# A change to a kernel

A Trainium2 kernel in Tile for eight cores. Each change is traced through the code before it is run; then its result is given, and at the end why.

## The inputs

From the reference program:

~~~python
D_MODEL = 1024
BATCH = 1
SEQ = 2048
DEPTH = 1
DEC_BATCH = 1
DEC_SEQ = 512
PAST_LEN = 128
HEAD_DIM = 64
A_HEADS = 8
A_WIDTH = A_HEADS * HEAD_DIM
B_HEADS = 4
B_QK_WIDTH = 2 * B_HEADS * HEAD_DIM
B_WIDTH = B_HEADS * 2 * HEAD_DIM
D_MIX = A_WIDTH + B_WIDTH
IN_SPLITS = (A_WIDTH, A_WIDTH, A_WIDTH, A_WIDTH, B_QK_WIDTH, B_QK_WIDTH, B_WIDTH, B_WIDTH)
D_IN_PROJ = A_WIDTH * 4 + B_QK_WIDTH * 2 + B_WIDTH * 2
DILATED_PATTERNS = ((128, 1), (512, 4), (2048, 16))
BAND_BLOCK = 64
DENSE_Q_BLOCK = 128
ROPE_THETA = 500000.0
ROPE_DIM = HEAD_DIM // 4
NORM_EPS = 1e-6
MASK_VALUE = -1e30
kernel_name = "hybrid_dilated_diff_encoder"
_drawn_inputs = setup_float32
def setup_float32(seed: int = 0) -> dict:
    key = jax.random.key(0)
    ks = jax.random.split(key, 16)
    f32 = jnp.float32
    return {
        "x_prompt": jax.random.normal(ks[0], (BATCH, SEQ, D_MODEL), f32),
        "x_sample": jax.random.normal(ks[1], (DEC_BATCH, DEC_SEQ, D_MODEL), f32),
        "c_prompt": jax.random.normal(ks[2], (BATCH, D_MODEL), f32),
        "c_sample": jax.random.normal(ks[3], (DEC_BATCH, D_MODEL), f32),
        "w_in": jax.random.normal(ks[4], (DEPTH, D_MODEL, D_IN_PROJ), f32) * D_MODEL ** -0.5,
        "w_out": jax.random.normal(ks[5], (DEPTH, D_MIX, D_MODEL), f32) * D_MIX ** -0.5,
        "g_pre": 1.0 + 0.02 * jax.random.normal(ks[6], (DEPTH, D_MODEL), f32),
        "g_post": 1.0 + 0.02 * jax.random.normal(ks[7], (DEPTH, D_MODEL), f32),
        "w_ada": jax.random.normal(ks[8], (DEPTH, D_MODEL, 3 * D_MODEL), f32) * (0.5 * D_MODEL ** -0.5),
        "b_ada": 0.01 * jax.random.normal(ks[9], (DEPTH, 3 * D_MODEL), f32),
        "lam_q1": 0.1 * jax.random.normal(ks[10], (DEPTH, HEAD_DIM), f32),
        "lam_k1": 0.1 * jax.random.normal(ks[11], (DEPTH, HEAD_DIM), f32),
        "lam_q2": 0.1 * jax.random.normal(ks[12], (DEPTH, HEAD_DIM), f32),
        "lam_k2": 0.1 * jax.random.normal(ks[13], (DEPTH, HEAD_DIM), f32),
        "g_sub": 1.0 + 0.02 * jax.random.normal(ks[14], (DEPTH, 2 * HEAD_DIM), f32),
    }
def setup_float32(seed=0):
    import zlib
    import numpy as np
    out = dict(_drawn_inputs(seed))
    spreads = {}
    factors = {'g_pre': 6.734,
     'g_post': 8.0,
     'b_ada': 3.918,
     'lam_q1': 8.0,
     'lam_q2': 3.569,
     'g_sub': 8.0}
    for name, (base, spread) in spreads.items():
        noise = np.random.default_rng([zlib.crc32(name.encode()), seed]).standard_normal(out[name].shape)
        drawn = base * np.exp(spread * noise) if base else spread * noise
        out[name] = __import__('jax').numpy.asarray(drawn.astype(out[name].dtype))
    for name, factor in factors.items():
        out[name] = (out[name] * factor).astype(out[name].dtype)
    return out
def setup_inputs():
    return {k: jnp.asarray(v).astype(jnp.bfloat16) for k, v in setup_float32(0).items()}
~~~

## The kernel

This version passes the check below. Parts that the changes do not touch are left out, as marked.

~~~python
import math
import numpy as np
import concourse.bass as bass
import concourse.tile as tile
from concourse import mybir
F32 = mybir.dt.float32
BF = mybir.dt.bfloat16
HF = mybir.dt.float16
ALU = mybir.AluOpType
ACT = mybir.ActivationFunctionType
AX = mybir.AxisListType
GROUP = [list(range(8))]
# ... lines 13 to 16 left out
PADDED = SO + 512 + 64
# ... lines 18 to 51 left out
    same = (c - n) % 4 == 0
# ... lines 53 to 59 left out
class Order:
    def __init__(self, **slots):
        self.free = dict.fromkeys(("PE", "A", "V", "P", "Y"), 0.0)
        self.ev, self.held = {}, {}
        self.slots = {k: [0.0] * n for k, n in slots.items()}
        self.threads = []
    def add(self, gen, pen=0.0):
# ... lines 67 to 109 left out
def kernel(tc, ins, outs):
    nc = tc.nc
    V, S, G, T, Y = nc.vector, nc.scalar, nc.gpsimd, nc.tensor, nc.sync
    lam_init = 0.8 - 0.6 * math.exp(0.0)
    import contextlib
    with contextlib.ExitStack() as st:
        P1 = st.enter_context(tc.tile_pool(name="const", bufs=1))
        W2 = st.enter_context(tc.tile_pool(name="work", bufs=2))
        PB = st.enter_context(tc.tile_pool(name="psb", bufs=2, space=bass.MemoryType.PSUM))
        PX = st.enter_context(tc.tile_pool(name="psx", bufs=2, space=bass.MemoryType.PSUM))
        PS = st.enter_context(tc.tile_pool(name="pss", bufs=2, space=bass.MemoryType.PSUM))
# ... lines 121 to 123 left out
        DR = st.enter_context(tc.tile_pool(name="dr", bufs=1, space=bass.MemoryType.DRAM))
        st.enter_context(nc.allow_non_contiguous_dma(reason="small strided loads"))
        pid = nc.partition_id()
        xp, xs = ins["x_prompt"], ins["x_sample"]
        start = contextlib.ExitStack()
        start.enter_context(tc.manual_schedule())
        idf = P1.tile([128, 128], F32, name="idf")
# ... lines 131 to 140 stand in the diff
        S.dma_start(crow[0:8, :], ins["c_prompt"][0].rearrange("(k p) -> k p", p=128))
        S.dma_start(crow[8:16, :], ins["c_sample"][0].rearrange("(k p) -> k p", p=128))
        wada = PE_.tile([128, 8, 384], BF, name="wada", tag="wh")
        Y.dma_start(wada[:], ins["w_ada"][0].rearrange("(k p) c -> p k c", p=128))
        xo = PE_.tile([128, 3, D], BF, name="xo", tag="xv")
# ... lines 146 to 152 left out
        Y.dma_start(bada[:], ins["b_ada"][0:1, :].to_broadcast([2, 384]))
        gpre = PE_.tile([8, 128], BF, name="gpre")
        Y.dma_start(gpre[:], ins["g_pre"][0].rearrange("(k p) -> k p", p=128))
        Y.dma_start(xo[0:64, 1, :], xrow(2))
        Y.dma_start(xo[64:128, 1, :], xrow(3))
        w_r = ins["w_in"][0].rearrange("(k p) c -> p k c", p=128)
        wv = P1.tile([128, 8, D], BF, name="wv", tag="wgv")
# ... lines 160 to 165 stand in the diff
        vrecv = P1.tile([128, 8, 3, 194], BF, name="vrecv")
        recv0 = P1.tile([128, 8, 192], HF, name="recv0")
        recv1 = P1.tile([128, 8, 192], HF, name="recv1")
        recv2 = P1.tile([64, 8, 192], HF, name="recv2")
        hb_f = hallb[:].rearrange("p s k t -> p s (k t)")
        ha_f = halla[:].rearrange("p s k t -> p s (k t)")
        vr_f = vrecv[:].rearrange("p r t f -> p r (t f)")
# ... lines 173 to 178 left out
        open_block(6, [modall[:], hb_f, ha_f, vr_f, recv0[:]])
        def send(out_t, in_t, **pattern):
            rs, c = sems.pop(0), cc
            inc = c.remote_dma_broadcast_einops(out_t, in_t, remote_sem=rs, **pattern)
# ... lines 183 to 188 stand in the diff
        S.activation(cth[:], crow[:], ACT.Tanh, scale=0.5)
        csil = P1.tile([16, 128], HF, name="csil")
        V.scalar_tensor_tensor(csil[:], cth[:], 1.0, crow[:], op0=ALU.add, op1=ALU.mult)
        ps = PS.tile([128, 16], HF, name="ps", tag="sm")
        T.transpose(ps[:], csil[:], idh[0:16, 0:16])
        cT = P1.tile([128, 16], HF, name="cT")
        V.tensor_copy(cT[:], ps[:])
        psm = PS.tile([2, 384], F32, name="psm", tag="sm")
        for k in range(8):
            T.matmul(psm[:], cT[:, k::8], wada[:, k, :], start=(k == 0), stop=(k == 7))
        mod = P1.tile([2, 384], F32, name="mod")
        xn = PE_.tile([128, 3, D], HF, name="xn")
        pts = {}
        def own_norm(j):
# ... lines 203 to 205 left out
            S.activation(junk[0:r, :], xo[0:r, j, :], ACT.Square, accum_out=ss[0:r, :])
            V.tensor_scalar(ss[0:r, :], ss[0:r, :], 1.0 / D, EPS, op0=ALU.mult, op1=ALU.add)
            G.tensor_tensor(ss[0:r, :], ss[0:r, :], mhalf[0:r, 0:1], op=ALU.pow)
            V.tensor_scalar(xn[0:r, j, :], xo[0:r, j, :], ss[0:r, :], None, op0=ALU.mult)
            pt = PX.tile([128, 8, 128], HF, name="pt", tag="ex") if j == 1 else PB.tile([128, 8, 128], HF, name="pt", tag="big")
# ... lines 211 to 234 left out
        def own_h(j):
            r = rows[j]
            ht, off, sq = dst[j]
            for k in range(8):
                if j == 2:
                    S.activation(ht[:, k, off:off + r], pts[j][:, k, 0:r], ACT.Identity,
                                 bias=modT[:, sq, k:k + 1], scale=sc[:, sq, k:k + 1])
                else:
                    V.tensor_scalar(ht[:, k, off:off + r], pts[j][:, k, 0:r], sc[:, sq, k:k + 1],
                                    modT[:, sq, k:k + 1], op0=ALU.mult, op1=ALU.add)
# ... lines 245 to 247 left out
        for j, seg in enumerate((0, 512, 2048, 2560)):
            Y.dma_start(wq[:, :, 64 * j:64 * j + 64], w_r[:, :, bass.ds(pid * 64 + seg, 64)])
# ... lines 250 to 257 left out
        vsend = PE_.tile([128, 8, 3, 194], BF, name="vsend", tag="xv")
        G.memset(vsend[64:128, :, 2, :], 0.0)
        G.memset(vsend[:, :, :, 64:65], 1.0)
        G.memset(vsend[:, :, :, 193:194], 1.0)
        own_h(2)
# ... lines 263 to 268 stand in the diff
        upKA = P1.tile([128, PADDED], HF, name="upKA")
        lowQB = P1.tile([128, 2560], HF, name="lowQB")
        lowKB = P1.tile([128, 2560], HF, name="lowKB")
        upQB = P1.tile([128, 2560], HF, name="upQB")
        upKB = P1.tile([128, 2560], HF, name="upKB")
        zer = P1.tile([128, 5, 65], BF, name="zer")
        G.memset(zer[:], 0.0)
        for a, b in ((0, PO), (PO + 2048, SO), (SO + 512, PADDED)):
            G.memset(lowKA[:, a:b], 0.0)
        G.memset(lowKA[64:128, SO:SO + 512], 1.0)
        G.memset(lowKA[64:128, PO:PO + 2048], 1.0)
        G.memset(lowQA[64:128, :], 0.0)
        G.memset(lowQB[64:128, :], 0.0)
        G.memset(lowKB[64:128, :], 1.0)
        vd = DR.tile([PADDED, 65], BF, name="vd")
        Y.dma_start(vd[0:PO, :].rearrange("(a p) d -> p a d", p=128), zer[:, 0:2, :])
        Y.dma_start(vd[PO + 2048:PO + 2048 + 256, :].rearrange("(a p) d -> p a d", p=128), zer[:, 0:2, :])
        Y.dma_start(vd[PO + 2048 + 256:SO, :], zer[0:64, 0, :])
        Y.dma_start(vd[SO + 512:PADDED, :], zer[0:64, 0, :])
        vsd = DR.tile([512, 129], BF, name="vsd")
# ... lines 289 to 295 stand in the diff
            return dict(emit=emit, st=st, **kw)
        def th_vown():
            for j in (0, 2, 1):
                for n in range(2):
                    def emit(j=j, n=n):
                        r = rows[j]
                        ht, off, sq = dst[j]
                        pv = PB.tile([128, 512], F32, name="pv", tag="big")
                        for k in range(8):
                            T.matmul(pv[0:r], ht[:, k, off:off + r], wv[:, k, 512 * n:512 * n + 512],
                                     start=(k == 0), stop=(k == 7))
                        if n == 0:
                            S.copy(vsend[0:r, :, j, 0:64], pv[0:r].rearrange("p (h e) -> p h e", h=8))
                        else:
                            vb = pv[0:r].rearrange("p (h e) -> p h e", h=4)
                            V.tensor_copy(vsend[0:r, 0::2, j, 65:193], vb)
                            S.copy(vsend[0:r, 1::2, j, 65:193], vb)
                    yield unit(emit, [("PE", 2.1), ("A", .5)] if n == 0 else [("PE", 2.1), ("V", .6), ("A", .5)],
                               deps=["hTa" if j == 1 else "hTb", "wv%d" % n], slot="big",
                               sets={"vown": 0.0} if (j, n) == (1, 1) else {})
            def emit():
                send(vr_f, vsend[:].rearrange("p r t f -> p r (t f)"), rearrange="R P S F -> S P R F")()
            yield unit(emit, [("P", .1)], deps=["vown"], sets={"vrecv": 9.0})
        hS = PE_.tile([128, 8, 512], HF, name="hS", tag="wh")
# ... lines 320 to 326 left out
        def th_mm():
            for g in (4, 0, 1, 2, 3):
                for h in range(2):
                    def emit(g=g, h=h):
                        if h == 0:
                            qks[g] = WE.tile([128, 4, 256], HF, name="qk", bufs=3)
# ... lines 333 to 340 left out
                    yield unit(emit, [("PE", 2.1), ("A", .5)], slot="ex", hold=[("qk", "qk%d" % g)] if h == 0 else [],
                               deps=["wq", "hS" if g == 4 else ("hallb" if g < 2 else "halla")],
                               sets={"mm%d" % g: 0.0} if h else {})
        def th_tr():
            for g in (4, 0, 1, 2, 3):
                def rope(g=g):
# ... lines 347 to 352 left out
                    G.tensor_tensor(t2[:, :, :, 0:8], x[:, :, :, 8:16], cs[:, :, :, 16:24].to_broadcast([128, 4, 4, 8]), op=ALU.mult)
                    G.tensor_tensor(t2[:, :, :, 8:16], x[:, :, :, 0:8], cs[:, :, :, 24:32].to_broadcast([128, 4, 4, 8]), op=ALU.mult)
                    G.tensor_tensor(x[:, :, :, 0:16], t1[:], t2[:], op=ALU.add)
                yield unit(rope, [("P", 2.3)], deps=["mm%d" % g], sets={"rope%d" % g: 0.0})
                def trans(a, g=g):
                    def tokview(tl, off, rows_):
                        if g == 4:
                            return tl[rows_, off + (0 if off else 2048):][:, 0:512]
                        w = tl[rows_, off:off + 2048].rearrange("p (c r i) -> p c r i", c=4, r=8)
                        return w[:, 2 * (g // 2):2 * (g // 2) + 2, 4 * (g % 2):4 * (g % 2) + 4, :]
                    lo, up = slice(0, 64), slice(64, 128)
                    ka = PO if g < 4 else SO
                    lq, uq, lk, uk = ((lowQA, upQA, lowKA, upKA), (lowQB, upQB, lowKB, upKB))[a]
                    tp = PS.tile([128, 4, 128], HF, name="tp", tag="sm")
                    for u in range(4):
                        T.transpose(tp[:, u, :], qks[g][:, u, 128 * a:128 * a + 128], idh[:])
                    def src(rows_, plain):
                        if g == 4 or plain:
                            return tp[rows_].rearrange("p a b -> p (a b)")
                        return tp[rows_].rearrange("p r (h i) -> p h r i", h=2)
                    q_lo, q_up = tokview(lq, 0, lo), tokview(uq, 0, up)
                    if a == 0:
                        k_lo, k_up, plain = tokview(lk, ka, lo), tokview(uk, ka, up), False
                    else:
# ... lines 377 to 383 stand in the diff
                                Y.dma_start(o_[:, hh], i_[:, hh])
# ... lines 385 to 393 stand in the diff
                    for h in range(2):
                        c = PO + 1024 * t + 512 * h
                        Y.dma_start(vd[c:c + 512, :].rearrange("(r i) d -> i r d", i=64),
# ... lines 397 to 430 stand in the diff
                    for k in range(8):
                        T.matmul(pg[:, 0:128], wg[:, k, 128 * f:128 * f + 128], hTa[:, k, :], start=(k == 0), stop=(k == 7))
                    for k in range(8):
                        T.matmul(pg[:, 128:320], wg[:, k, 128 * f:128 * f + 128], hTb[:, k, :], start=(k == 0), stop=(k == 7))
                    th = W2.tile([128, 320], F32, name="th")
                    S.activation(th[:], pg[:], ACT.Tanh, scale=0.5)
                    V.scalar_tensor_tensor(GT[:, f, :], th[:], 1.0, pg[:], op0=ALU.add, op1=ALU.mult)
                    G.tensor_scalar(GT[:, f, :], GT[:, f, :], gs8[:] if f >= 4 else 0.5, None, op0=ALU.mult)
                yield unit(emit, [("PE", 1.35), ("A", .35), ("V", .4), ("P", 1.0)], deps=["wg"], slot="sm",
                           sets={"G": 0.0} if f == 7 else {})
            def emit():
                wo = P1.tile([128, 8, D], BF, name="wo", tag="wgv")
                wo_box.append(wo)
                Y.dma_start(wo[:], ins["w_out"][0].rearrange("(k p) c -> p k c", p=128))
            yield unit(emit, [("Y", .6)], deps=["G"], sets={"wo": 9.0})
        def cols(base, start, n, step):
            a = base + start
# ... lines 448 to 461 left out
        QO = (0, 2048)
        KO = (PO, SO)
        def qsel(tl, seq, kind, d):
            b = d.get("b", 0)
# ... lines 466 to 472 stand in the diff
                lo = 64 if d["b"] == 0 else 0
                hi = 192 if d["b"] == d["L"] - 1 else 256
            return lo, hi
        def dil_max_group(seq, kind, grp):
            w = 256 if kind == "W" else 128
            m = mAs[seq]
            pm = PB.tile([128, 2, 512], F32, name="pm", tag="big")
            for i, d in enumerate(grp):
# ... lines 481 to 484 left out
                T.matmul(pm[:, half, o + lo:o + hi], qsel(q, seq, kind, d),
                         ksel(k, seq, kind, d, start + lo, hi - lo), start=True, stop=True)
            mask = {"W": mW, "F": mF, "H": mH}[kind]
            for i, d in enumerate(grp):
# ... lines 489 to 491 left out
                V.tensor_tensor_reduce(out=jk[:, lo:hi], in0=pm[:, half, o + lo:o + hi], in1=mask[:, lo:hi],
                                       scale=1.0, scalar=-3e38, op0=ALU.add, op1=ALU.max,
                                       accum_out=m[:, d["mi"]:d["mi"] + 1])
        def dil_units(seq, groups, deps):
            for kind, grp in groups:
                yield unit(lambda kind=kind, grp=grp: dil_max_group(seq, kind, grp),
                           [("PE", .5), ("V", 1.35 if kind == "W" else .9)], deps=deps, slot="big")
        def dil_fin(seq):
            n = 4 if seq == 0 else 1
            m = mAs[seq]
            x = {}
            def one():
                x["pr"] = pr = PB.tile([n, 2, 512], F32, name="pr", tag="big")
                for u in range(4):
                    T.matmul(pr[:, 0, 128 * u:128 * u + 128], m[:, u:4 * n:4], nidf[:], start=True, stop=True)
                for r in range(4):
                    T.matmul(pr[:, 1, r::4], m[:, 4 * n + n * r:4 * n + n * r + n], nidf[:], start=True, stop=True)
                if seq == 0:
                    x["p2"] = p2 = PS.tile([n, 512], F32, name="pr2", tag="sm")
                    for i in range(32):
                        T.matmul(p2[:, 16 * i:16 * i + 16], nidf[:, i::32], m[:, 32:48], start=True, stop=True)
                with tc.high_priority():
                    if seq == 0:
                        mm1 = P1.tile([n, 512], F32, name="mm1")
                        V.tensor_copy(mm1[:], pr[:, 0, :])
                        V.tensor_tensor(mm1[:], mm1[:], pr[:, 1, :], op=ALU.min)
                        mh = P1.tile([n, 512], HF, name="mh")
                        V.tensor_tensor(mh[:], mm1[:], p2[:], op=ALU.min)
                        Y.dma_start(lowQA[64:65, 0:2048].rearrange("o (b t) -> o b t", b=4), mh[:])
                    else:
# ... lines 522 to 532 stand in the diff
            for u in range(0, 4, 2 if a == 4 else 1):
                def emit(u=u):
                    q = slice(c0 + 128 * u, c0 + 128 * u + 128)
                    pm = PB.tile([128, 2, 512], F32, name="pm", tag="big")
                    if a == 4:
                        q2 = slice(c0 + 128 * u + 128, c0 + 128 * u + 256)
                        T.matmul(pm[:, 0, :], lowQB[0:64, q], lowKB[0:64, 2048:2560], start=True, stop=True)
                        T.matmul(pm[:, 1, :], upQB[64:128, q2], upKB[64:128, 2048:2560], start=True, stop=True)
                        V.tensor_reduce(ngs[a][:, u:u + 2], pm[:], axis=AX.X, op=ALU.max, negate=True)
                    else:
                        k = 1024 * hh
                        T.matmul(pm[:, 0, :], lowQB[0:64, q], lowKB[0:64, k:k + 512], start=True, stop=True)
                        T.matmul(pm[:, 1, :], upQB[64:128, q], upKB[64:128, k + 512:k + 1024], start=True, stop=True)
                        V.tensor_reduce(mxs[a][:, u, hh:hh + 1], pm[:].rearrange("p a b -> p (a b)"), axis=AX.X, op=ALU.max)
                deps = ["B4"] if a == 4 else ["B%d" % g for g in range(2 * max(hh, a // 2) + 2)]
                yield unit(emit, [("PE", .45), ("V", 1.13)], deps=deps, slot="big")
        def max_fin(a):
            c0 = 512 * a
            def emit():
                if a < 4:
# ... lines 553 to 574 stand in the diff
                yield from max_units(a, 1)
                yield from max_fin(a)
        def th_dil_fin(seq, dep):
            for u in dil_fin(seq):
                u.setdefault("deps", []).append(dep)
                yield u
        od.add(th_vown(), -1.0)
        od.add(th_hs())
        od.add(th_mm(), 0.3)
        od.add(th_tr())
        od.add(th_max(), 0.1)
        od.add(th_dil_fin(1, "dm1"))
        od.add(th_dil_fin(0, "dm0"))
# ... lines 588 to 594 stand in the diff
        WE3 = st.enter_context(tc.tile_pool(name="pework", bufs=6, reuse_waits="tile"))
        WO = st.enter_context(tc.tile_pool(name="owork", bufs=2, reuse_waits="tile"))
        WL = st.enter_context(tc.tile_pool(name="latework", bufs=2, reuse_waits="tile"))
        vd1 = PL.tile([128, 17, 65], BF, name="vd1")
        vd4 = PL.tile([128, 5, 4, 65], BF, name="vd4")
# ... lines 600 to 604 left out
        def th_late():
            def emit():
                Y.dma_start(vd1[:], vd[PO - 64:PO - 64 + 17 * 128, :].rearrange("(c p) d -> p c d", p=128))
                Y.dma_start(vd4[:].rearrange("p c r d -> p c (r d)"),
                            vd[0:2560, :].rearrange("(c i r) d -> i c (r d)", c=5, r=4))
                Y.dma_start(vd16[:].rearrange("p r d -> p (r d)"), vd[PO:PO + 2048, :].rearrange("(j r) d -> j (r d)", r=16))
                Y.dma_start(vs1[:], vd[SO - 64:SO - 64 + 5 * 128, :].rearrange("(c p) d -> p c d", p=128))
                Y.dma_start(vs4[:].rearrange("p r d -> p (r d)"), vd[SO:SO + 512, :].rearrange("(j r) d -> j (r d)", r=4))
                Y.dma_start(vBs[:], vsd[:, :].rearrange("(c p) d -> p c d", p=128))
            yield unit(emit, [("Y", 3.0)], deps=["vd"], sets={"vlate": 4.0, "vBs": 4.0})
            def emit():
                for i, (r, sq) in enumerate(((slice(0, 128), 0), (slice(0, 64), 0), (slice(64, 128), 1))):
# ... lines 617 to 638 left out
        def th_dil(order):
            for a in order:
# ... lines 641 to 674 left out
                for i, (bl, mask, jb, count) in enumerate(pieces):
# ... lines 676 to 681 left out
                    yield unit(emit, [("PE", .6), ("A", .52)] + ([("V", .35)] if count else []), slot="ex",
                               hold=[("pe", "pe%d_%d" % (a, i))], deps=["mrowA%d" % seq], sets={"P%d_%d" % (a, i): 0.0})
# ... lines 684 to 690 left out
                yield unit(emit, [("PE", 1.6), ("A", .5)], slot="sm", deps=["vlate"] + ["P%d_%d" % (a, i) for i in range(len(pieces))],
                           drop=["pe%d_%d" % (a, i) for i in range(len(pieces))], sets={"ob%d" % a: 0.0})
# ... lines 693 to 703 left out
        def th_exp(order):
            for a in order:
# ... lines 706 to 708 left out
                for e in range(2):
                    for kk in range(0, nk, 2):
                        def emit(e=e, kk=kk):
                            if kk == 0:
                                pts_[a, e] = WL.tile([128, 16, 256], BF, name="PT")
# ... lines 714 to 718 left out
                        yield unit(emit, [("PE", .27), ("A", .52)], slot="ex", deps=["mrowB%d" % a],
                                   hold=[("PT", "PT%d%d" % (a, e))] if kk == 0 else [],
                                   sets={"E%d%d" % (a, e): 0.0} if kk == nk - 2 else {})
        def th_av(order):
            for a in order:
                seq = 1 if a == 4 else 0
                nk = 4 if seq else 16
                for e in range(2):
                    for v in range(2):
# ... lines 728 to 738 left out
                        yield unit(emit, [("PE", .068 * nk), ("V", .4), ("A", .28)], slot="sm",
                                   deps=["E%d%d" % (a, e), "vBs" if seq else "vrecv"], drop=["PT%d%d" % (a, e)] if v else [],
                                   sets={"AV%d" % a: 0.0} if e and v else {})
        ogs = []
        def th_x(order):
            for i, a in enumerate(order):
                def emit(i=i, a=a):
                    if i == 2:
                        block.close()
                        ogs.extend(WO.tile([128, 8, D], BF, name="o%d" % j, tag="o") for j in range(2))
                        open_block(5, [recv1[:], recv2[:], ogs[0][:], ogs[1][:]])
                    send(recvs[a], sends[a], rearrange="R P S F -> S P R F")()
                yield unit(emit, [("P", .3)], deps=["AV%d" % a, "D%d" % a], sets={"recv%d" % a: 5.0})
        GCOL = ((128, 192), (0, 256), (64,))
        def th_fin(j, deps):
# ... lines 754 to 756 left out
            def emit():
                x["y"] = y = WF.tile([128, D], BF, name="y")
                G.tensor_copy(y[0:r, 0:512].rearrange("p (h e) -> p h e", h=8), rv[0:r, :, 0:64])
                x["dd"] = dd = WF.tile([128, 4, 128], F32, name="dd")
                V.scalar_tensor_tensor(dd[0:r], rv[0:r, 1::2, 64:192], nlam[0:r], rv[0:r, 0::2, 64:192],
                                       op0=ALU.mult, op1=ALU.add)
                x["sv"] = sv = W2.tile([128, 4], F32, name="sv")
                junk = W2.tile([128, D], BF, name="junk", tag="junk")
                for h in range(4):
# ... lines 766 to 772 stand in the diff
            yield unit(emit, [("V", .65)], deps=["f%d" % j], sets={"fy%d" % j: 0.0})
            def emit():
                x["yT"] = yT = WF.tile([128, 8, 128], BF, name="yT")
                pt = PS.tile([128, 8, 128], BF, name="pty", tag="sm")
                for k in range(8):
                    T.transpose(pt[:, k, 0:r], x["y"][0:r, 128 * k:128 * k + 128], idb[0:r, 0:r])
                for i, c in enumerate(GCOL[j]):
                    V.tensor_tensor(yT[:, :, 64 * i:64 * i + 64], pt[:, :, 64 * i:64 * i + 64], GT[:, :, c:c + 64], op=ALU.mult)
            yield unit(emit, [("PE", .6), ("V", .7)], slot="sm", deps=["fy%d" % j, "G"], sets={"fT%d" % j: 0.0})
            def emit():
# ... lines 783 to 786 left out
                if j == 2:
                    pgs = [PX.tile([128, 512], F32, name="pgx", tag="ex")[0:r] for _ in range(2)]
                else:
                    pg = PB.tile([128, 2, 512], F32, name="pgo", tag="big")
                    pgs = [pg[0:r, n, :] for n in range(2)]
                for n in range(2):
                    for k in range(8):
                        T.matmul(pgs[n], x["yT"][:, k, 0:r], wo_box[0][:, k, 512 * n:512 * n + 512],
                                 start=(k == 0), stop=(k == 7))
                    S.activation(junk[0:r, 512 * n:512 * n + 512], pgs[n], ACT.Square, scale=1.0 / 32, accum_out=ss[0:r, n:n + 1])
                    V.tensor_tensor(tt[0:r, n, :], pgs[n], gg[0:r, min(j, 1), 128 + 512 * n:640 + 512 * n], op=ALU.mult)
# ... lines 798 to 804 stand in the diff
                if j == 2:
                    block.close()
                    o2 = WO.tile([64, 8, D], BF, name="o2", tag="o")
                    open_block(1, [o2[:]])
                    send(o2[:], ot[0:r], repeat="R p f -> S p R f")()
# ... lines 810 to 812 left out
                send(o[:], ot[:], repeat="R p f -> S p R f")()
                for h, d in enumerate((0, 512) if j == 0 else (1024, None)):
                    dst_ = outs[1][0] if d is None else o0[d:d + 512, :]
                    Y.dma_start(dst_.rearrange("(r i) d -> i r d", r=8), o[64 * h:64 * h + 64])
            yield unit(emit, [("P", .3), ("Y", 1.0)], deps=["fo%d" % j], sets={"out%d" % j: 15.0})
        order = (0, 1, 4, 2, 3)
        od.add(th_late())
        od.add(th_exp(order), 0.1)
        od.add(th_av(order), 0.2)
        od.add(th_dil(order), 0.0)
        od.add(th_x(order))
        od.add(th_fin(0, ["recv0", "recv1"]), 0.5)
# ... lines 825 to 827 stand in the diff
~~~

## The check

Each version is built for the chip and then run in the instruction-level simulator with its race detector on. The run must end, and the outputs must be finite and agree with the reference within bounds. A version can fail by a data race, a semaphore race, a deadlock, NaN or inf, wrong values, a read of memory that it has not written, or a refusal by the build. The simulator fills memory that was never written with NaN and refuses most reads of bytes that still belong to an earlier tile. Tile gives a tile its slot at its first write; tiles of one tag take their slots in the order in which the code first writes them, while other ready work may be reordered; a deadlock over slots is found when the kernel is built.

## Change 1, to the kernel above

~~~diff
--- before.py
+++ after.py
@@ -131,10 +131,6 @@
         G.memset(idf[:], 0.0)
         G.affine_select(out=idf[:], in_=idf[:], compare_op=ALU.not_equal, fill=1.0, base=0,
                         pattern=[[-1, 128]], channel_multiplier=1)
-        nidf = P1.tile([128, 128], F32, name="nidf")
-        G.memset(nidf[:], 0.0)
-        G.affine_select(out=nidf[:], in_=nidf[:], compare_op=ALU.not_equal, fill=-1.0, base=0,
-                        pattern=[[-1, 128]], channel_multiplier=1)
         mhalf = P1.tile([128, 4], F32, name="mhalf")
         G.memset(mhalf[:], -0.5)
         crow = PE_.tile([16, 128], BF, name="crow")
@@ -160,6 +156,16 @@
         Y.dma_start(wv[:, :, 0:512], w_r[:, :, 1024:1536])
         gpost = P1.tile([128, D], BF, name="gpost")
         Y.dma_start(gpost[:], ins["g_post"][0:1, :].to_broadcast([128, D]))
+        lamv = P1.tile([128, 4, 64], BF, name="lamv")
+        gsT = P1.tile([128, 1], BF, name="gsT")
+        gs8 = P1.tile([128, 1], F32, name="gs8")
+        nlam = P1.tile([128, 1], F32, name="nlam")
+        lt = P1.tile([128, 2, 64], F32, name="lt")
+        l2 = P1.tile([128, 2], F32, name="l2")
+        gd = DR.tile([48, 128], F32, name="gd")
+        for j, n in enumerate(("lam_q1", "lam_k1", "lam_q2", "lam_k2")):
+            Y.dma_start(lamv[:, j, :], ins[n][0:1, :].to_broadcast([128, 64]))
+        Y.dma_start(gsT[:], ins["g_sub"][0].unsqueeze(1))
         modall = PE_.tile([48, 128], F32, name="modall")
         halla = PE_.tile([128, 8, 8, 128], HF, name="halla")
         hallb = PE_.tile([128, 8, 8, 192], HF, name="hallb")
@@ -183,6 +189,8 @@
             return lambda: c.wait_inc(rs, inc, acquire=[out_t])
         idh = P1.tile([128, 128], HF, name="idh")
         V.tensor_copy(idh[:], idf[:])
+        nidf = P1.tile([128, 128], HF, name="nidf")
+        V.tensor_scalar(nidf[:], idf[:], -1.0, None, op0=ALU.mult)
         idb = P1.tile([128, 128], BF, name="idb")
         V.tensor_copy(idb[:], idf[:])
         cth = P1.tile([16, 128], F32, name="cth")
@@ -263,6 +271,13 @@
         got_b = send(hb_f, hTb[:].rearrange("p k t -> p (k t)"), repeat="R p f -> S p R f")
         own_h(1)
         got_a = send(ha_f, hTa[:].rearrange("p k t -> p (k t)"), repeat="R p f -> S p R f")
+        V.tensor_scalar(gs8[:], gsT[:], 0.5 * (1.0 - lam_init), None, op0=ALU.mult)
+        V.tensor_tensor(lt[:], lamv[:, 0::2, :], lamv[:, 1::2, :], op=ALU.mult)
+        V.tensor_reduce(l2[:], lt[:], axis=AX.X, op=ALU.add)
+        S.activation(l2[:], l2[:], ACT.Exp)
+        V.tensor_tensor(nlam[:], l2[:, 1:2], l2[:, 0:1], op=ALU.subtract)
+        V.tensor_scalar(nlam[:], nlam[:], -lam_init, None, op0=ALU.add)
+        Y.dma_start(gd[:, :], modall[:])
         lowQA = P1.tile([128, 2560], HF, name="lowQA")
         lowKA = P1.tile([128, PADDED], HF, name="lowKA")
         upQA = P1.tile([128, 2560], HF, name="upQA")
@@ -289,7 +304,7 @@
         vBs = P1.tile([128, 4, 129], BF, name="vBs")
         got_b()
         got_a()
-        od = Order(big=2, ex=2, sm=2, PT=2, qk=3, pe=6)
+        od = Order(big=2, ex=2, sm=2, PT=2, qk=3, pe=6, fin=1)
         od.free.update(PE=15.0, A=17.0, V=18.5, P=30.0, Y=19.0)
         od.ev.update(hTb=17.2, hTa=18.5, wv0=11.0, wv1=17.5, hallb=27.0, halla=36.0, wq=27.0, zero=0.0)
         def unit(emit, st, **kw):
@@ -377,7 +392,7 @@
                         k_lo, k_up, plain = lk[lo, 512 * g:512 * g + 512], uk[up, 512 * g:512 * g + 512], True
                     cp = V.tensor_copy if a == 0 else S.copy
                     cp(q_lo, src(lo, False))
-                    cp(k_up, src(up, plain))
+                    S.copy(k_up, src(up, plain))
                     for o_, i_, p_ in ((q_up, q_lo, False), (k_lo, k_up, plain)):
                         if g < 4 and not p_:
                             for hh in range(2):
@@ -385,9 +400,9 @@
                         else:
                             Y.dma_start(o_, i_)
                 yield unit(lambda g=g, trans=trans: trans(1), [("PE", .6), ("A", .5), ("A", .5), ("Y", 1.6)], slot="sm",
-                           deps=["rope%d" % g], sets={"B%d" % g: 5.0})
-                yield unit(lambda g=g, trans=trans: trans(0), [("PE", .6), ("V", .35), ("V", .35), ("Y", 2.0)], slot="sm",
-                           deps=["rope%d" % g], drop=["qk%d" % g], sets={"A%d" % g: 5.0, "tr%d" % g: 0.0})
+                           deps=["rope%d" % g], sets={"B%d" % g: 4.5})
+                yield unit(lambda g=g, trans=trans: trans(0), [("PE", .6), ("V", .35), ("A", .5), ("Y", 2.4)], slot="sm",
+                           deps=["rope%d" % g], drop=["qk%d" % g], sets={"A%d" % g: 4.5, "tr%d" % g: 0.0})
         def th_values():
             def emit():
                 for t in range(2):
@@ -397,34 +412,15 @@
                                     vrecv[64 * h:64 * h + 64, :, t, 0:65])
                 Y.dma_start(vd[SO:SO + 512, :].rearrange("(r i) d -> i r d", i=64), vrecv[0:64, :, 2, 0:65])
                 Y.dma_start(vsd[:, :].rearrange("(r i) d -> i r d", i=64), vrecv[0:64, :, 2, 65:194])
-            yield unit(emit, [("Y", 3.5)], deps=["vrecv", "tr1"], sets={"vd": 2.5})
+            yield unit(emit, [("Y", 3.5)], deps=["vrecv", "tr3"], sets={"vd": 2.5})
         wg = P1.tile([128, 8, D], BF, name="wg", tag="wgv")
-        lamv = P1.tile([128, 4, 64], BF, name="lamv")
-        gsT = P1.tile([128, 1], BF, name="gsT")
         GT = P1.tile([128, 8, 320], BF, name="GT")
-        gs8 = P1.tile([128, 1], F32, name="gs8")
-        nlam = P1.tile([128, 1], F32, name="nlam")
-        lt = P1.tile([128, 2, 64], F32, name="lt")
-        l2 = P1.tile([128, 2], F32, name="l2")
-        gd = DR.tile([48, 128], F32, name="gd")
         wo_box = []
         def th_gates():
             def emit():
-                Y.dma_start(wg[:, :, 0:512], w_r[:, :, 1536:2048])
-                Y.dma_start(wg[:, :, 512:1024], w_r[:, :, 3584:4096])
-                for j, n in enumerate(("lam_q1", "lam_k1", "lam_q2", "lam_k2")):
-                    Y.dma_start(lamv[:, j, :], ins[n][0:1, :].to_broadcast([128, 64]))
-                Y.dma_start(gsT[:], ins["g_sub"][0].unsqueeze(1))
-                Y.dma_start(gd[:, :], modall[:])
-            yield unit(emit, [("Y", 4.0)], deps=["vown", "tr4"], sets={"wg": 10.0})
-            def lam():
-                V.tensor_scalar(gs8[:], gsT[:], 0.5 * (1.0 - lam_init), None, op0=ALU.mult)
-                V.tensor_tensor(lt[:], lamv[:, 0::2, :], lamv[:, 1::2, :], op=ALU.mult)
-                V.tensor_reduce(l2[:], lt[:], axis=AX.X, op=ALU.add)
-                S.activation(l2[:], l2[:], ACT.Exp)
-                V.tensor_tensor(nlam[:], l2[:, 1:2], l2[:, 0:1], op=ALU.subtract)
-                V.tensor_scalar(nlam[:], nlam[:], -lam_init, None, op0=ALU.add)
-            yield unit(lam, [("V", .7), ("A", .1), ("V", .3)], deps=["wg"])
+                S.dma_start(wg[:, :, 0:512], w_r[:, :, 1536:2048])
+                S.dma_start(wg[:, :, 512:1024], w_r[:, :, 3584:4096])
+            yield unit(emit, [("A", 1.2)], deps=["vown"], sets={"wg": 9.0})
             for f in range(8):
                 def emit(f=f):
                     pg = PS.tile([128, 320], F32, name="pg", tag="sm")
@@ -466,7 +462,7 @@
             return tl[:, cols(QO[seq], d["r"] + 128 * b * d["dil"], 128, d["dil"])]
         def ksel(tl, seq, kind, d, start, n):
             return tl[:, cols(KO[seq], d["r"] + start * d["dil"], n, d["dil"])]
-        mAs = [P1.tile([128, 48], F32, name="mA0"), P1.tile([128, 8], F32, name="mA1")]
+        mAs = [P1.tile([128, 48], HF, name="mA0"), P1.tile([128, 8], HF, name="mA1")]
         def span(kind, d):
             lo, hi = 0, 256 if kind == "W" else 128
             if kind == "W":
@@ -522,11 +518,11 @@
                         V.tensor_copy(lowQA[64:65, 2048:2560], pr[:, 0, :])
                         V.tensor_tensor(lowQA[64:65, 2048:2560], lowQA[64:65, 2048:2560], pr[:, 1, :], op=ALU.min)
             if seq == 0:
-                yield unit(one, [("PE", 2.6), ("V", 2.0), ("Y", .6)], slot="big", hold=[("sm", "mxsm")], drop=["mxsm"],
+                yield unit(one, [("PE", 1.5), ("V", 1.8), ("Y", .6)], slot="big", hold=[("sm", "mxsm")], drop=["mxsm"],
                            sets={"mrowA0": 2.5})
             else:
-                yield unit(one, [("PE", 1.2), ("V", 1.2)], slot="big", sets={"mrowA1": 0.0})
-        ngs = [P1.tile([128, 4], F32, name="ng%d" % a) for a in range(5)]
+                yield unit(one, [("PE", .6), ("V", 1.2)], slot="big", sets={"mrowA1": 0.0})
+        ngs = [P1.tile([128, 4], HF, name="ng%d" % a) for a in range(5)]
         mxs = [P1.tile([128, 4, 2], F32, name="mx%d" % a) for a in range(4)]
         def max_units(a, hh):
             c0 = 512 * a
@@ -553,22 +549,21 @@
                     V.tensor_reduce(ngs[a][:], mxs[a][:], axis=AX.X, op=ALU.max, negate=True)
             yield unit(emit, [("V", .1)], sets={"ng%d" % a: 0.0})
             def emit():
-                pr = PS.tile([1, 512], F32, name="prb", tag="sm")
+                pr = PS.tile([1, 512], HF, name="prb", tag="sm")
                 for u in range(4):
-                    T.transpose(pr[:, 128 * u:128 * u + 128], ngs[a][:, u:u + 1], idf[:])
+                    T.transpose(pr[:, 128 * u:128 * u + 128], ngs[a][:, u:u + 1], idh[:])
                 S.copy(lowQB[64:65, c0:c0 + 512], pr[:])
             yield unit(emit, [("PE", .6), ("A", .5)], deps=["ng%d" % a], slot="sm", sets={"mrowB%d" % a: 0.0})
         def th_max():
             g0, g1 = qtiles(0), qtiles(1)
             yield from max_units(4, 0)
+            yield from max_units(0, 0)
             yield from max_fin(4)
             yield from dil_units(1, g1, ["A4"])
             od.ev["dm1"] = od.free["V"]
-            yield from max_units(0, 0)
-            yield from dil_units(0, g0[0:2], ["A0", "A1"])
             yield from max_units(0, 1)
             yield from max_fin(0)
-            yield from dil_units(0, g0[2:], ["A0", "A1", "A2", "A3"])
+            yield from dil_units(0, g0, ["A0", "A1", "A2", "A3"])
             od.ev["dm0"] = od.free["V"]
             for a in (1, 2, 3):
                 yield from max_units(a, 0)
@@ -588,7 +583,7 @@
         od.add(th_values())
         od.add(th_gates(), 0.4)
         od.run(until=lambda: "B3" in od.ev and "A3" in od.ev)
-        start.close()
+        pass
         early.close()
         PL = st.enter_context(tc.tile_pool(name="late", bufs=1, reuse_waits="tile"))
         WF = st.enter_context(tc.tile_pool(name="fin", bufs=1, reuse_waits="tile"))
@@ -766,7 +761,7 @@
                     S.activation(junk[0:r, 0:128], dd[0:r, h, :], ACT.Square, accum_out=sv[0:r, h:h + 1])
                 V.tensor_scalar(sv[0:r], sv[0:r], 1.0 / 128, EPS, op0=ALU.mult, op1=ALU.add)
                 G.tensor_tensor(sv[0:r], sv[0:r], mhalf[0:r], op=ALU.pow)
-            yield unit(emit, [("V", .7), ("A", 1.3), ("V", .1), ("P", 1.0)], deps=deps, sets={"f%d" % j: 0.0})
+            yield unit(emit, [("V", .7), ("A", 1.3), ("V", .1), ("P", 1.0)], deps=deps, hold=[("fin", "fin%d" % j)], sets={"f%d" % j: 0.0})
             def emit():
                 V.tensor_tensor(x["y"][0:r, 512:1024].rearrange("p (h e) -> p h e", h=4), x["dd"][0:r],
                                 x["sv"][0:r].unsqueeze(2).to_broadcast([r, 4, 128]), op=ALU.mult)
@@ -798,7 +793,7 @@
                 V.tensor_scalar(ss[0:r, 0:1], ss[0:r, 0:1], ss[0:r, 1:2], EPS, op0=ALU.add, op1=ALU.add)
                 G.tensor_tensor(ss[0:r, 0:1], ss[0:r, 0:1], mhalf[0:r, 0:1], op=ALU.pow)
                 V.scalar_tensor_tensor(ot[0:r], tt[0:r].rearrange("p a b -> p (a b)"), ss[0:r, 0:1], xr[0:r, j, :], op0=ALU.mult, op1=ALU.add)
-            yield unit(emit, [("PE", 4.2), ("A", .6), ("V", .9), ("P", .6), ("V", 1.2)], hold=[("big", "pg%d" % j)], drop=["pg%d" % j],
+            yield unit(emit, [("PE", 4.2), ("A", .6), ("V", .9), ("P", .6), ("V", 1.2)], hold=[("big", "pg%d" % j)] if j < 2 else [], drop=["fin%d" % j] + (["pg%d" % j] if j < 2 else []),
                        deps=["fT%d" % j, "wo", "gg"], sets={"fo%d" % j: 0.0})
             def emit():
                 o0, ot = outs[0][0], x["ot"]
@@ -825,3 +820,4 @@
         od.add(th_fin(1, ["recv2", "recv4"]), 0.5)
         od.add(th_fin(2, ["recv3"]), 0.5)
         od.run()
+        start.close()
~~~

### Trace

1. Hunks in order.
- `nidf` F32 and its Pool writers go; an HF `nidf` is made by V after `idh`.
- `lamv`, `gsT`, `gs8`, `nlam`, `lt`, `l2`, `gd` and their loads move up, after `gpost`.
- The lambda arithmetic and the `gd` store move to after the `halla` send.
- `Order` gains `fin=1`.
- `trans(0)` copies `k_up` with S; costs and event delays change.
- `th_values` waits for "tr3" instead of "tr1".
- `th_gates` loads `wg` from the S queue after "vown"; the `lam` unit goes.
- `mAs`, `ngs` and the PSUM tile `prb` become HF; the transpose uses `idh`.
- `th_max` is reordered.
- `start.close()` moves to the end, so manual scheduling covers the whole kernel.
- `th_fin` holds "fin" from its first unit to the output-projection unit; j=2 no longer holds "big".

2. `V.tensor_scalar(nidf[:], idf[:], -1.0, None, op0=ALU.mult)` reads `idf`, written by G at the top. The result is -1 on the diagonal and -0.0 elsewhere, exact in fp16. V takes F32 in and HF out in SBUF. The printed readers are all in `dil_fin`, emitted much later. Closed by program position.

3. Does each `dil_fin` matmul pair equal dtypes? `m[:, u:4 * n:4]` with `nidf[:]`: both HF. `m[:, 4 * n + n * r:...]` with `nidf`: both HF. `nidf[:, i::32]` (columns i, i+32, i+64, i+96, so 4) with `m[:, 32:48]`: both HF. Outputs `pr` and `p2` stay F32, as a PSUM matmul output must. For seq 0, u=0 takes columns 0,4,8,12; u=3 takes 3,7,11,15; r=0 takes 16 to 19 and r=3 takes 28 to 31; i=0 writes columns 0 to 15 and i=31 writes 496 to 511. For seq 1, n=1: u takes columns 0 to 3 and r takes 4 to 7, of 8. Shapes unchanged.

4. Can an fp16 maximum become infinite, so that 0 times inf gives NaN in these matmuls? The accumulator is `op1=ALU.max` over score plus mask. A row with no admitted key would hold the mask value, which could overflow. The bodies of the masks are left out; the W windows keep 64 columns on either side of the 128 queries, clipped only at the ends by `lo = 64` and `hi = 192`, so each query's own position stays inside. The scores: `h` is about 7 in size, `w_in` preserves scale, so q and k are about 7 and a 64-term dot product has a spread near 400, tails a few thousand. The limit of fp16 is about 65000. Moreover the final row goes into HF `lowQA[64:65]` anyway, so the finite range was already required of the minimum of these values. Individual maxima are no larger in order.

5. Does earlier rounding spoil values? The row is a softmax shift used as an extra contraction row (`lowKA[64:128, ...]` is 1.0), and numerator and denominator see the same shift. An fp16 error at a few thousand is a unit or two, before any score scale. It was rounded to HF before as well. Harmless to the ratio.

6. `ngs[a]` HF: for a=4 `V.tensor_reduce(ngs[a][:, u:u + 2], ...)` writes columns 0,1 then 2,3; for a<4 one reduce writes four. Output is SBUF, so the PSUM narrow-write hazard does not arise. The reduction is a max, with no accumulating sum. Whether the builder restricts an fp16 maximum output is not printed; a sum check would not bear on it.

7. `T.transpose(pr[:, 128*u:128*u+128], ngs[a][:, u:u+1], idh[:])`: input, identity and output are HF. The Trainium skill's PSUM page says transposes write the input dtype and that a 2-byte transpose writes two slots per 4-byte word. Runs start at 0, 256, 512, 768 bytes and have 128 elements, even and unit step, so every element lands at its address. Clearing of written bits by later transposes is harmless, since nothing accumulates. `S.copy` reads HF from PSUM, legal. Closed.

8. Moved lambda work. `lamv` columns j=0..3 and `gsT` are written by Y loads before V reads them; Tile makes the waits. `lt` is [128,2,64], reduced to `l2` F32, then Exp, subtract, add, in the same dependency order. Last readers, `gs8[:]` in `th_gates` and `nlam[0:r]` in `th_fin`, use the same names. The loop variables `j, n` now live in kernel scope; the printed closures take theirs as parameters, defaults or local loops.

9. `Y.dma_start(gd[:, :], modall[:])`: is `modall` received by then? `own_h` reads `modT` and `sc`, whose making is left out, and both printed `own_h` calls precede it. `modall` is acquired by the first block, and the mod exchange must have been awaited to make them. The move is earlier than the old unit but after that use.

10. `wg` shares slot "wgv" (bufs=1) with `wv` and `wo`. The S DMA is emitted only after "vown", set by (j,n)=(1,1), the last `th_vown` matmul unit; all `wv` readers are already emitted. `wo` is emitted after "G", set at f=7, after the last `wg` reader. The chain wv, wg, wo has no backward edge. Dropping "tr4" loses no data: `wg` does not depend on it, and the `gd` store and lambda loads left with it.

11. `S.copy(k_up, src(up, plain))` writes `upKA[64:128]` from `tp` partitions 64 to 127, while V reads 0 to 63 of the same bank. These are different quadrants, and Tile serialises this same-bank pair of two engines within one tile anyway. The Y copies after them wait on whichever engine wrote.

12. `th_values` with "tr3": `tr3` is set with `A3`, so it may run after `early.close()`. It reads `vrecv` (P1) and writes `vd`, `vsd` (DR), none in the closed pools. `th_late` depends on "vd". No cycle: `th_tr` does not need "vd".

13. `th_max`: `max_units(0,0)` needs B0,B1; g=4 comes first in `th_tr`, then 0,1. `max_fin(4)` follows the writers of `ngs[4]`. `dil_units(1)` needs A4, then `dm1`; `max_units(0,1)` needs B0 to B3; `dil_units(0, g0)` needs A0 to A3, then `dm0`. `th_tr` needs the slot "sm" and the "mm" events of `th_mm`, not `th_max`. No thread waits on itself.

14. Manual scheduling to the end: can program order deadlock on a slot? A tile must not be first written, with no slot of its tag free, while an older holder still has unemitted readers that stand behind that write. PSUM tiles in the printed bodies live inside one unit. `qk`, `pe` and `PT` are held by Order at 3, 6 and 2, equal to their bufs. `WF` has bufs=1 and carries `y`, `dd`, `yT` over four units; without a hold fin1 could write `y` before fin0's transposes were emitted. The new `fin=1` hold, taken at the first unit and dropped at the projection, rules that out.

15. `ot` outlives the "fin" drop, being read in the out unit, and its pool is left out. Out0 is ready at "fo0", while the next projection waits for three more units, so out0 comes first under an earliest-start rule; the rule's body is left out. j=2 uses two `pgx` tiles of "ex" (bufs=2) within a unit, so losing the "big" hold costs only bookkeeping; its drop is conditional likewise.

16. `o2` is the third "o" tile; a slot frees once out0's stores have finished. Out2 after out1 matters, since out2 closes the block: fin1 needs recv2 and recv4, fin2 needs recv3, which `order` sends last, and fin1 is added first. Remote waits in `send(...)()` follow their own send on every core with the same emitted order, so no cross-core cycle appears.

17. No fault is established. The riskiest new thing is program order over the single-buffered `WF` tiles, closed by `hold=[("fin", "fin%d" % j)]`; next are the fp16 maxima, finite by step 4. What remains is unseen: pool closing and block handling under manual scheduling, and `ot`. Forecast: the version passes; a deadlock is the leading alternative.

Verdict before the run: it passes the check (chance of passing: 79 in 100).

### Result

The version passed the check.

## Why change 1 passed

A near version deadlocked:

~~~text
concourse.bass_interp.DeadlockException: Deadlock detected!
Tile yT_2505 (needed by I-2515, InstTensorTensor from kernel.py::780) is waiting for a slot of tag 'yT' (without tag= or offset=, a tile's tag is its name) of pool 'fin' (bufs=1); all of that tag's slots are held by yT_2440.
If the tiles on a line above must be live at the same time, raise bufs= for their tag or give some of them another tag.
Core 0, ins I-2516, InstTensorTensor from kernel.py::780 deadlocked waiting for instruction I-2515, InstTensorTensor from kernel.py::780 to start in instruction I-2516
[cut]
~~~

From that version to this one (the hunks that bear on the fault; 12 others are left out):

~~~diff
--- before.py
+++ after.py
@@ -290,5 +305,5 @@
         got_b()
         got_a()
-        od = Order(big=2, ex=2, sm=2, PT=2, qk=3, pe=6)
+        od = Order(big=2, ex=2, sm=2, PT=2, qk=3, pe=6, fin=1)
         od.free.update(PE=15.0, A=17.0, V=18.5, P=30.0, Y=19.0)
         od.ev.update(hTb=17.2, hTa=18.5, wv0=11.0, wv1=17.5, hallb=27.0, halla=36.0, wq=27.0, zero=0.0)
@@ -799,5 +794,5 @@
                 G.tensor_tensor(ss[0:r, 0:1], ss[0:r, 0:1], mhalf[0:r, 0:1], op=ALU.pow)
                 V.scalar_tensor_tensor(ot[0:r], tt[0:r].rearrange("p a b -> p (a b)"), ss[0:r, 0:1], xr[0:r, j, :], op0=ALU.mult, op1=ALU.add)
-            yield unit(emit, [("PE", 4.2), ("A", .6), ("V", .9), ("P", .6), ("V", 1.2)], hold=[("big", "pg%d" % j)], drop=["pg%d" % j],
+            yield unit(emit, [("PE", 4.2), ("A", .6), ("V", .9), ("P", .6), ("V", 1.2)], hold=[("big", "pg%d" % j)] if j < 2 else [], drop=["fin%d" % j] + (["pg%d" % j] if j < 2 else []),
                        deps=["fT%d" % j, "wo", "gg"], sets={"fo%d" % j: 0.0})
             def emit():
~~~

The place most likely to break is the tail. `start.close()` now stands after the last `od.run()`, so the order in which `Order` emits units is the order that must work, and pool `fin` has `bufs=1`. A chunk's `yT` is first written in one unit, by the `GCOL` multiplies, and last read in the next unit, by the matmuls on `x["yT"]`. If another chunk's multiplies are emitted between them, the new `yT` waits for a slot whose reader stands later in program order.

The near version's run shows this wait: `yT_2505` waits for pool `fin`, "all of that tag's slots are held by yT_2440", at the multiplies on `kernel.py::780`. The hunks printed between the two versions leave the line of `start.close()` alone, so both are taken to close `start` late. In the kernel before the change the same unguarded units stood after an early `start.close()`, so manual scheduling did not cover them.

Here `fin=1`, `hold=[("fin", "fin%d" % j)]` on the first unit and `drop=["fin%d" % j]` on the projection unit let one chunk at a time through. `y` and `dd` are covered likewise: their last printed reads come before the drop. The rule is slot allocation at first write, from the check and the message.

On a chip. No chip run of this version is shown, and a pass in the simulator leaves that open.

The trace in hindsight. The forecast was right, and step 14 decided it: the "fin" hold over the single-buffered tiles. Step 4's finiteness rests on an estimate of score sizes and on mask bodies that are left out; the pass settles it for these inputs in the simulator only. Steps 9, 15 and 16 rest partly on left-out lines: the making of `modT`, the pool of `ot`, and the body of `Order`. Step 6 left open whether the builder accepts an HF maximum; the build did. Step 17's doubts about closing pools under manual scheduling and about `ot` are settled by the run, and its leading alternative, deadlock, is what the near version met.

To carry over. When manual scheduling is extended over units that share single-buffered tiles, check that the ordering code, by a held slot or otherwise, keeps the next first write of them behind the unit that last reads them.
